# A change to a kernel

A Trainium2 kernel in raw Bass. Each change is traced through the code before it is run; then its result is given, and at the end why.

## The inputs

From the reference program:

~~~python
D_MODEL = 1024
BATCH = 1
SEQ = 128
DEPTH = 2
DEC_BATCH = 1
DEC_SEQ = 512
PAST_LEN = 128
GRID_W = 64
N_MOD = 9
D_FF = 2816
H_MLA = 8
QK_NOPE = 64
ROPE_DIM = 32
V_HD = 64
Q_LORA = 256
KV_LORA = 128
D_MLA = H_MLA * V_HD
MLA_SCALE = (QK_NOPE + ROPE_DIM) ** -0.5
H_RWKV = 4
RWKV_HD = 64
D_RWKV = H_RWKV * RWKV_HD
LORA_WA = 64
LORA_G = 128
RWKV_COLS = 3 * D_RWKV + 4 * LORA_WA + LORA_G
DECAY_SCALE = 0.6065306597126334
RWKV_GN_EPS = 64e-5
H_RET = 4
RET_DK = 64
RET_DV = 64
D_RET = H_RET * RET_DV
RET_CHUNK = 128
RET_COLS = 2 * H_RET * RET_DK + 3 * D_RET
RET_GN_EPS = 1e-5
D_MIX = D_MLA + D_RWKV + D_RET
IN_COLS = Q_LORA + KV_LORA + ROPE_DIM + RWKV_COLS + RET_COLS
ROPE_BASE = 10000.0
Q_BLOCK = 128
NORM_EPS = 1e-6
kernel_name = 'hybrid_mla_rwkv7_retention_prefix_dit_step'
_drawn_inputs = setup_inputs
def setup_inputs(seed: int = 0) -> dict:
    key = jax.random.key(seed)
    keys = jax.random.split(key, 40)
    counter = [0]
    def nk():
        kk = keys[counter[0]]
        counter[0] += 1
        return kk
    def nrm(shape, s=1.0):
        return s * jax.random.normal(nk(), shape, jnp.float32)
    def gain(shape):
        return 1.0 + nrm(shape, 0.05)
    rwkv_off = jnp.array([0.0, 0.0, 0.0, 0.0, 0.85, 1.0, 0.0, 1.0], jnp.float32)[None, :, None]
    rwkv_sc = jnp.array([0.5, 0.5, 0.5, 0.5, 0.05, 0.05, 0.1, 0.05], jnp.float32)[None, :, None]
    return {
        'x_prompt': nrm((BATCH, SEQ, D_MODEL)),
        'x_sample': nrm((DEC_BATCH, DEC_SEQ, D_MODEL)),
        'cache_mla_ckv': nrm((DEC_BATCH, DEPTH, PAST_LEN, KV_LORA)),
        'cache_mla_krope': nrm((DEC_BATCH, DEPTH, PAST_LEN, ROPE_DIM)),
        'state_rwkv': nrm((DEC_BATCH, DEPTH, 2, H_RWKV, RWKV_HD, RWKV_HD), 0.5),
        'state_ret': nrm((DEC_BATCH, DEPTH, 2, H_RET, RET_DK, RET_DV), 0.5),
        'c': nrm((DEC_BATCH, D_MODEL)),
        'c_ctx': nrm((D_MODEL,)),
        'norm_g': gain((DEPTH, 6, D_MODEL)),
        'w_mod': nrm((DEPTH, D_MODEL, N_MOD * D_MODEL), D_MODEL ** -0.5),
        'b_mod': nrm((DEPTH, N_MOD * D_MODEL), 0.02),
        'ffn_wi': nrm((DEPTH, 2, D_MODEL, 2 * D_FF), D_MODEL ** -0.5),
        'ffn_wo': nrm((DEPTH, 2, D_FF, D_MODEL), D_FF ** -0.5),
        'w_in': nrm((DEPTH, D_MODEL, IN_COLS), D_MODEL ** -0.5),
        'w_out': nrm((DEPTH, D_MIX, D_MODEL), D_MIX ** -0.5),
        'mla_norm_q': gain((DEPTH, Q_LORA)),
        'mla_norm_kv': gain((DEPTH, KV_LORA)),
        'mla_wq_up': nrm((DEPTH, Q_LORA, H_MLA * (QK_NOPE + ROPE_DIM)), Q_LORA ** -0.5),
        'mla_wkv_up': nrm((DEPTH, KV_LORA, H_MLA * (QK_NOPE + V_HD)), KV_LORA ** -0.5),
        'rwkv_mu': jax.random.uniform(nk(), (DEPTH, RWKV_COLS), jnp.float32),
        'rwkv_vec': rwkv_off + rwkv_sc * nrm((DEPTH, 8, D_RWKV)),
        'rwkv_lora_up': nrm((DEPTH, 4, LORA_WA, D_RWKV), 0.5 * LORA_WA ** -0.5),
        'rwkv_g_up': nrm((DEPTH, LORA_G, D_RWKV), LORA_G ** -0.5),
        'ret_gn': gain((DEPTH, 2, D_RET)),
    }
def setup_inputs(seed=0):
    import zlib
    import numpy as np
    out = dict(_drawn_inputs(seed))
    spreads = {}
    factors = {'cache_mla_ckv': 2.959, 'cache_mla_krope': 5.228, 'state_rwkv': 12.058, 'mla_norm_q': 8.0}
    for name, (base, spread) in spreads.items():
        noise = np.random.default_rng([zlib.crc32(name.encode()), seed]).standard_normal(out[name].shape)
        drawn = base * np.exp(spread * noise) if base else spread * noise
        out[name] = __import__('jax').numpy.asarray(drawn.astype(out[name].dtype))
    for name, factor in factors.items():
        out[name] = (out[name] * factor).astype(out[name].dtype)
    return out
~~~

## The kernel

This version passes the check below. Parts that the changes do not touch are left out, as marked.

~~~python
from contextlib import ExitStack
import numpy as np
import concourse.bass as bass
from concourse import mybir
F32 = mybir.dt.float32
F32R = mybir.dt.float32r
ALU = mybir.AluOpType
ACT = mybir.ActivationFunctionType
AX = mybir.AxisListType.X
P = 128
D = 1024
KD = D // P
DEPTH = 2
LAT, CTX, PAST = 512, 128, 128
TOK = LAT + CTX
NT = TOK // P
NL = LAT // P
D_FF = 2816
NF = D_FF // P
H_MLA, NOPE, ROPE, VHD = 8, 64, 32, 64
# ... lines 21 to 30 left out
SUBS = ("ffn", "mix", "ffn")
# ... lines 32 to 52 left out
LOW_SLOT = {"ffn": (10, 11, 13), "mix": (7, 8, 8)}
CUT_SLOT = {"ffn": (12, 14), "mix": (6, 7)}
GATE_SLOT = {"ffn": (5, 6, 7, 8), "mix": (4, 4, 5, 5)}
# ... lines 56 to 61 stand in the diff
def rw_col(t):
    return 1 + P * t if t < NL else 2 + LAT
C_GQ, C_GKV, C_MU, C_V4, C_V5, C_V6, C_AB, C_N = 0, 2, 3, 12, 14, 16, 18, 22
KK_BANK = (1, 3)
STATE_BANK = (7, 5, 7)
def flip(c):
    return 4 * (c % 2)
def wa_bank(c, d):
    return 6 + d if c == 0 else (5 + 2 * d) ^ flip(c - 1)
# ... lines 71 to 83 left out
        self.at, self.end = start, start + size
# ... lines 85 to 89 left out
def build(nc, i, o):
    ctx = ExitStack()
    with ctx:
        base = (nc.sbuf_base + 127) // 128 * 128
        whole = Fixed(base, nc.sbuf_usable_end - base)
        def place(name, shape, at, dt=F32):
# ... lines 96 to 167 left out
        PS = ctx.enter_context(nc.psum_tensor("PS", [P, 8, 512], F32))
# ... lines 169 to 181 left out
        s_mm = sem("mod_multiplied")
# ... lines 183 to 309 left out
        sml = keep("sml", [P, 40])
        half = keep("half", [P, 8])
# ... lines 312 to 315 left out
        mla_o = place("mla_o", [P, NT, 512], at_mz)
# ... lines 317 to 332 left out
        Pm = keep("Pm", [P, 2, TOK], rb)
        PT = keep("PT", [P, 2, TOK], rb)
# ... lines 335 to 338 left out
        mx = keep("mx", [P, 40], rb)
        nb = keep("nb", [P, 40], rb)
        rsum = keep("rsum", [P, 40], rb)
        rinv = keep("rinv", [P, 40], rb)
# ... lines 343 to 390 left out
        kk = keep("kk", [P, 2, RWW], rb)
# ... lines 392 to 403 left out
        X = [keep(f"X{d}", [P, NH, P], rq) for d in range(2)]
# ... lines 405 to 432 left out
        GN = ((yc, sqg, gst), (yc2, sqg2, gst2))
        S = {}
        def stage(name, per):
            S[name] = Stage(ctx.enter_context(nc.semaphore(name)), per)
        def series(name, per, *names):
            s_ = ctx.enter_context(nc.semaphore(name))
            for turn, one in enumerate(names):
                S[one] = Stage(s_, per, turn, len(names))
# ... lines 441 to 449 left out
        for name, per in (("rs_q", 3), ("kr", 3), ("kr_all", 1), ("kr_rest", 3), ("q_mm", 8), ("q_top", 8),
                          ("q_rope", 24), ("k_mm", 4), ("k_even", 4), ("k_odd", 4), ("v_mm", 6),
                          ("v_out", 6), ("s_mm", 40), ("p_exp", 40), ("pv", 40)):
            stage(name, per)
        series("probs_turned", 40, "p_T5", "p_T")
        series("probs_turned_out", 40, "pt5", "pt")
        series("squares_gained", 1, "sq_qkv", "q_gained")
        series("mean_squares", 1, "ms_q", "ms_kv")
        series("kv_latent", 1, "rc_kv", "ckv")
        series("kv_sums", 1, "ss_qkv", "rt_kv")
        series("cached_kv", 1, "co_T", "co")
        series("row_maxima", 40, "s_max", "s_bias")
        series("attended", 5, "r_inv", "o_out")
        for name, per in (("rot_mm", 4), ("rot_sin", 4), ("rot_cos", 4), ("roped", 4), ("kt_T", 5), ("kt_out", 5),
                          ("v_decayed", 5), ("kv_mm", 5), ("kv_out", 5), ("ret_chain", 12), ("rs_mm", 5), ("rs_masked", 5),
                          ("q_decayed", 4), ("ro_mm", 5), ("ret_in", 2)):
            stage(name, per)
        for name, per in (("gn_sq", 10), ("gn_scaled", 10), ("g_silu", 1), ("g_gain", 5)):
            stage(name, per)
        series("gated", 5, "g_mul", "ret_o")
        series("gn_statistics", 10, "gn_sum", "gn_mean", "gn_centred")
        stage("gn_ss", 10)
        series("gn_rstd", 10, "gn_ms", "gn_rs")
        for name, per in (("mix_constants", 5), ("nbr_sum", 9), ("own_part", 9), ("shifted", 9), ("kk_inv", 4), ("lora_act", 2)):
            stage(name, per)
        series("chunk_tensor", 5, "wa_mm", "cs_mm", "tok_T")
        series("chunk_scalar", 5, "w_tanh", "a_tanh", "decays", "p_inv", "alpha_tok", "kappa_tok")
        series("chunk_vector", 5, "w_bias", "w_sig", "a_sig", "pc", "alpha", "rho", "b_a", "beta", "rk", "beta_tok", "v_tok",
               "bv")
        series("chunk_gpsimd", 5, "kd_a", "kd", "kd_sum", "kappa")
        series("solve_products", 5, "lb_mm0", "lb_mm1", "lk_mm0", "lk_mm1", "lv_mm0", "lv_mm1")
        series("masked_products", 5, "lm40", "lm41")
        series("chunk_rows_out", 5, "lb0", "lb1", "lko0", "lko1")
# ... lines 483 to 489 stand in the diff
        stage("t10", 30)
        stage("t11", 30)
        series("solve_results", 5, "gh_mm0", "gh_mm1", "fin_mm0", "fin_mm1", "yl_mm0", "yl_mm1")
        series("gh_out", 5, "gh0", "gh1")
        series("yl", 5, "yl_out0", "yl_out1")
        series("n", 5, "n_out0", "n_out1")
        series("mt_rg", 4, "mt_out0", "rg_out0", "mt_out1", "rg_out1")
        for d in range(2):
            for name, per in (("x", 50), ("xt", 10), ("dx_mm", 25)):
                stage(name + str(d), per)
        for name, per in (("gate_mm", 5), ("gate_out", 5), ("cols_T", 6), ("cols_out", 6)):
            stage(name, per)
        series("states", 3, "st_mm", "st_out")
        series("latent_y", 4, "y_mm", "y_sum")
        series("all_columns", 2, "all_T", "all_out")
        series("rwkv_finish", 5, "y_dirs", "y_gain", "y_bonus", "rwkv_o")
        def until(eng, l, name, k):
            if S[name].per * l + k > 0:
                eng.wait_ge(S[name].sem, S[name].value(l, k))
        def PP(bank, at, n):
            return PSF[:, bank * 512 + at:bank * 512 + at + n]
        def mix_tables(sp, l):
# ... lines 512 to 514 left out
            for dst, src in ((cosm[:], i["cosm"]), (sinm[:], i["sinm"]), (wk[:], i["wk"][l]), (wv[:], i["wv"][l]),
                             (ckvT[:, 0:PAST], i["ckvc"][l]), (krT[0:ROPE, 0:PAST], i["krc"][l])):
                sp.dma_start(dst, src).then_inc(S["mla_tables"].sem, 16)
        def mix_sync(sp, l):
# ... lines 519 to 522 left out
            for dst, src in ((permT[:], i["permT"]), (dmask[:], i["dmask"]), (xi[:], i["xi"]), (zeta[:], i["zeta"]),
                             (gch[:], i["gch"]), (rgn[:], i["rgn"][l]),
                             (Rall[:, 0, 0, :, :], i["st_ret"][l][:, 0]), (Rall[:, NL - 1, 1, :, :], i["st_ret"][l][:, 1])):
                sp.dma_start(dst, src).then_inc(S["ret_tables"].sem, 16)
            until(sp, l, "q_rope", 24)
            until(sp, l, "co", 1)
            for dst, src in ((cosr[:], i["cosr"]), (sinr[:], i["sinr"])):
                sp.dma_start(dst, src).then_inc(S["ret_tables"].sem, 16)
# ... lines 531 to 536 left out
            for dst, src in ((v01[:], i["v01"][l]), (upw[:], i["upw"][l]), (upa[:], i["upa"][l]), (hsel[:], i["hsel"]),
                             (tri[:], i["tri"]), (lvl[:], i["lvl"])):
                sp.dma_start(dst, src).then_inc(S["lora_tables"].sem, 16)
            until(sp, l, "ret_o", 5)
            for dst, src in ((id64[:], i["id64"]), (mask2[:], i["mask2"])):
                sp.dma_start(dst, src).then_inc(S["rwkv_tables"].sem, 16)
            until(sp, l, "o_out", 5)
            until(sp, l, "mix_stored", 48)
            for dst, src in ((STa[:, 0, 0, :, :], i["st_rwkv"][l][:, 0]),
                             (STa[:, NL - 1, 1, :, :], i["st_rwkv"][l][:, 1])):
                sp.dma_start(dst, src).then_inc(S["rwkv_states"].sem, 16)
            until(sp, l, "wa_mm", 5)
            until(sp, l, "w_bias", 5)
            for dst, src in ((gup[:], i["gup"][l]), (v7[:], i["v7"][l])):
                sp.dma_start(dst, src).then_inc(S["finish_tables"].sem, 16)
# ... lines 552 to 555 left out
        def split(bank, rows=P):
            return ((0, 384, PSF[0:rows, bank * 512 + P:bank * 512 + 512]),
                    (384, TOK, PSF[0:rows, bank * 512 + 512:bank * 512 + 768]))
        def mix_squares(pe, l):
            until(pe, l, "sq_qkv", 1)
            pe.wait_ge(s_me, MOD_FIRST + 1 + MOD_STAGES.index(3 * l + 1))
# ... lines 562 to 568 left out
        def mix_tensor(pe, l):
# ... lines 570 to 575 left out
            def vals(kt, bank):
                pe.matmul(PS[:, bank, :], ckvT[:, kt * P:(kt + 1) * P], wv[:], start=True, stop=True)\
# ... lines 578 to 596 left out
            for kt in range(1, 4):
                vals(kt, 2 + kt)
# ... lines 599 to 605 left out
            vals(4, 2)
            until(pe, l, "v_out", 2)
            vals(5, 3)
# ... lines 609 to 615 stand in the diff
                else:
                    until(pe, l, "v_out", 6)
                    query_out(1)
# ... lines 619 to 627 left out
                    for a, z, dst in split(b):
                        mm = pe.matmul(dst, q, KT[0:96, h, a:z], start=True, stop=True)
                else:
# ... lines 631 to 637 stand in the diff
                    pe.transpose(PP(2 * (x_ % 2), 0, P), Pm[:, x_ % 2, 4 * P:5 * P], ident[:]).then_inc(S["p_T5"].sem, 1)
                for kt in range(4 if t < NL else 1):
# ... lines 640 to 655 stand in the diff
            def rotate(f):
                if f:
                    until(pe, l, "rot_sin", f)
# ... lines 659 to 673 left out
            def kv(t):
# ... lines 675 to 678 left out
                for h in range(NH):
                    ft, pr = divmod(h, 2)
# ... lines 681 to 695 left out
            def ret_out(t):
# ... lines 697 to 703 left out
                for d in range(2):
                    for h in range(NH):
                        for at in (slice(0, 64), slice(64, P)):
                            mm = pe.matmul(dst(d, h)[at], Sm[:, h, d, at], retv[:, t, h * HD:(h + 1) * HD],
                                           start=(d == 0 and h < 2), stop=(t == NL and d == 1 and h >= 2))
                if t < NL:
                    for d in range(2):
                        for h in range(NH):
                            ft, pr = divmod(h, 2)
                            r = slice(pr * HD, (pr + 1) * HD)
# ... lines 714 to 716 left out
            def beside(x_):
# ... lines 718 to 720 left out
                if x_ == 5:
                    query_out(7)
                    pe.transpose(PS[:, 6, 0:P], ckvT[:, PAST + LAT:PAST + TOK], ident[:])
                    pe.transpose(PS[:, 6, P:P + ROPE], mz[0:ROPE, 3, LAT:TOK], ident[0:ROPE, 0:ROPE])\
# ... lines 725 to 731 left out
                if 0 <= x_ - OUT_STEP < 2 * NT:
                    t, part = divmod(x_ - OUT_STEP, 2)
                    if part == 0:
                        ret_scores(t)
                    else:
                        ret_out(t)
                if x_ == 30:
# ... lines 739 to 748 stand in the diff
            scores(1)
            for x_ in range(40):
                if x_ < 5:
                    if x_ in (1, 3):
# ... lines 753 to 764 left out
        def first_half_out(a_, l, q):
            n, j = 3 * l + 1, q % 2
            a_.wait_ge(s_in, u0(n) + q + 1)
            src = PP(3 * j, P, TOK)
            if q < 2 or q in (6, 7):
                dst = {0: mz[:, 0, :], 1: mz[:, 2, :], 6: rqk[:, 0, :], 7: rqk[:, 2, :]}[q]
                a_.activation(dst, src, ACT.Copy).then_inc(s_ea, 1)
            elif q < 8:
                f = {2: RW_R, 3: RW_K, 4: RW_V, 5: RW_ZW}[q]
                a_.activation(rwz[:, f, 1:1 + LAT], src[:, 0:LAT], ACT.Copy)
                a_.activation(rwz[:, f, 2 + LAT:2 + TOK], src[:, LAT:TOK], ACT.Copy).then_inc(s_ea, 1)
            elif q == 8:
                a_.activation(rwz[:, RW_ZG, 1:1 + 384], src[:, 0:384], ACT.Copy).then_inc(s_ea, 1)
# ... lines 778 to 783 left out
        def mix_scalar_ahead(a_, l, q):
# ... lines 785 to 790 left out
            if q == 7:
                until(a_, l, "sq_qkv", 1)
                for k in range(2):
                    m = a_.activation(mz[:, k, :], mz[:, k, :], ACT.Copy, scale=mcol[:, C_GQ + k:C_GQ + k + 1])
# ... lines 795 to 802 left out
        def mix_scalar(a_, l, first_cuts):
# ... lines 804 to 807 left out
            def vals(kt):
                until(a_, l, "v_mm", kt + 1)
                bank = (2, 3, 4, 5, 2, 3)[kt]
                a_.activation(V[:, kt, :], PS[:, bank, :], ACT.Copy).then_inc(S["v_out"].sem, 1)
# ... lines 812 to 817 left out
            for kt in range(4):
                vals(kt)
            top(0, 6)
            top(1, 0)
            vals(4)
# ... lines 823 to 837 stand in the diff
                    until(a_, l, "p_T5", x_ + 1)
                    a_.activation(PT[:, x_ % 2, 512:TOK], PP(2 * (x_ % 2), 0, P), ACT.Copy).then_inc(S["pt5"].sem, 1)
                until(a_, l, "p_T", x_ + 1)
                w = 512 if t < NL else P
                a_.activation(PT[:, x_ % 2, 0:w], PS[:, 4, 0:w], ACT.Copy).then_inc(S["pt"].sem, 1 if t < NL else 2)
            def beside(x_):
# ... lines 844 to 855 left out
                t, part = divmod(x_ - OUT_STEP - 2, 2)
                if part == 0 and 0 <= t < NT:
# ... lines 858 to 861 left out
                    lora_tanh(a_, l, RW_ZG)
                if x_ == 29:
                    key_squares(a_, l)
                if x_ == 32:
                    prep_scalar(a_, l, 0, 0)
                if x_ in (35, 36):
                    prep_scalar(a_, l, 0, x_ - 34)
            until(a_, l, "rs_q", 3)
            probs(0)
            for x_ in range(40):
                if x_ < 5:
                    top(x_ + 3, 6)
# ... lines 874 to 891 left out
        def gn_square(a_, l, x_):
# ... lines 893 to 895 left out
            yc_, sqg_, _ = GN[x_ // NT]
            a_.activation(sqg_[:, x_ % 2, :], yc_[:, x_ % 2, :], ACT.Square).then_inc(S["gn_sq"].sem, 1)
        def second_half_out(v_, l, q):
# ... lines 899 to 908 left out
            elif q < 8:
# ... lines 910 to 912 left out
                v_.tensor_copy(rwz[:, f, 2 + LAT:2 + TOK], lo_[:, P:2 * P]).then_inc(s_eb, 1)
            elif q == 8:
                v_.tensor_copy(rwz[:, RW_ZG, 1 + 384:1 + LAT], PS[:, 3 * j + 1, 0:P])
                v_.tensor_copy(rwz[:, RW_ZG, 2 + LAT:2 + TOK], PS[:, 3 * j + 1, P:2 * P]).then_inc(s_eb, 1)
            else:
                dst = retv if q == 11 else gts[:, :, (q - 9) * 256:(q - 8) * 256]
                v_.tensor_copy(dst[:, 2:5, :], PP(3 * j + 1, 0, 768).rearrange("p (t n) -> p t n", t=3)).then_inc(s_eb, 1)
        def gn_stats(v_, l, x_, src):
            yc_, _, gst_ = GN[x_ // NT]
            sl = x_ % 2
            v_.reduce_sum(gst_[:, sl, 0, :].rearrange("p (q r) -> p q r", r=2), src, AX).then_inc(S["gn_sum"].sem, 1)
# ... lines 924 to 930 left out
        def gn_squares(v_, l, x_):
            _, sqg_, gst_ = GN[x_ // NT]
# ... lines 933 to 935 left out
        def gn_scale(v_, l, x_):
            yc_, _, gst_ = GN[x_ // NT]
# ... lines 938 to 941 left out
        def mix_vector_ahead(v_, l, q):
# ... lines 943 to 946 left out
            if q == 9:
# ... lines 948 to 950 left out
                v_.tensor_scalar(rtmp[:], PP(6, P, TOK), 1.0 / KVL, NORM_EPS, ALU.mult, ALU.add).then_inc(S["ms_kv"].sem, 1)
# ... lines 952 to 962 left out
        def mix_vector(v_, l, first_cuts):
# ... lines 964 to 986 left out
            v_.tensor_copy(KT[64:96, 0:2, :], krT[0:32, :].unsqueeze(1).broadcast_to([32, 2, PAST + TOK]))\
                .then_inc(S["kr_all"].sem, 1)
            q_rope(0, 6)
# ... lines 990 to 1008 stand in the diff
                if f >= 2:
                    mm_("roped", f - 1)
                v_.tensor_tensor(rot[:, f % 2, :], PP(6, P, TOK), sinr[:], ALU.mult).then_inc(S["rot_sin"].sem, 1)
# ... lines 1012 to 1024 left out
            def masked(t):
# ... lines 1026 to 1028 left out
                for pr in range(2):
                    m = v_.tensor_tensor(Sm[:, pr:NH:2, :, :],
                                         PS[:, 6 + pr, 0:256].rearrange("p (f n) -> p f n", f=2).unsqueeze(2)
                                         .broadcast_to([P, 2, 2, P]), dmask[:, pr:NH:2, :, :], ALU.mult)
# ... lines 1033 to 1043 left out
            def beside(x_):
# ... lines 1045 to 1057 left out
                t, part = divmod(x_ - OUT_STEP, 2)
                if part == 0 and 0 <= t < NT:
                    masked(t)
                if part == 0 and 0 < t <= NT:
                    gn_squares(v_, l, t - 1)
                if part == 1 and 0 <= t < NT:
# ... lines 1064 to 1066 left out
                    gn_stats(v_, l, t, PS[:, 6:8, 0:256].rearrange("p r (q v) -> p q r v", v=HD))
                if part == 1 and 0 < t < NT:
                    finish(t - 1)
# ... lines 1070 to 1086 stand in the diff
                    zg_sigmoid(v_, l)
            until(v_, l, "rs_q", 3)
            row_max(0)
            row_max(1)
# ... lines 1091 to 1102 stand in the diff
            until(po, l, "gn_ss", x_ + 1)
            po.tensor_scalar(gst_[:, x_ % 2, 2, :], gst_[:, x_ % 2, 2, :], 1.0 / HD, eps, ALU.mult, ALU.add)\
                .then_inc(S["gn_ms"].sem, 1)
            until(po, l, "gn_ms", x_ + 1)
            po.tensor_tensor(gst_[:, x_ % 2, 3, :], gst_[:, x_ % 2, 2, :], powe[:], ALU.pow).then_inc(S["gn_rs"].sem, 1)
        def mix_gpsimd(po, l):
            until(po, l, "ms_q", 1)
            po.tensor_tensor(sml[:, 8:8 + NT], sml[:, 0:NT], powe[:, 0:NT], ALU.pow).then_inc(S["rs_q"].sem, 1)
            until(po, l, "rs_q", 1)
            po.tensor_scalar(sml[:, 16:16 + NT], sml[:, 8:8 + NT], MLA_SCALE, None, ALU.mult).then_inc(S["rs_q"].sem, 2)
# ... lines 1113 to 1115 left out
            for hp in range(1, 4):
                until(po, l, "kr_rest", hp - 1)
                po.tensor_copy(KT[64:96, 2 * hp:2 * hp + 2, :],
                               krT[0:32, :].unsqueeze(1).broadcast_to([32, 2, PAST + TOK])).then_inc(S["kr_rest"].sem, 1)
# ... lines 1120 to 1123 left out
            def decayed(t):
                if t >= 2:
                    until(po, l, "kv_mm", t - 1)
                po.tensor_tensor(vz[:, t % 2, :, :, :],
                                 retv[:, t, :].rearrange("p (h v) -> p h v", v=HD).unsqueeze(2)
                                 .broadcast_to([P, NH, 2, HD]),
                                 zeta[:].unsqueeze(3).broadcast_to([P, NH, 2, HD]), ALU.mult)\
                    .then_inc(S["v_decayed"].sem, 1)
            def q_decayed(t):
                if t >= 2:
                    until(po, l, "ro_mm", t - 1)
                po.tensor_tensor(qxi[t % 2][:], rqk[:, 0:2, t * P:(t + 1) * P].unsqueeze(1).broadcast_to([P, 2, 2, P]),
# ... lines 1136 to 1175 left out
        def shift_gpsimd(po, l):
# ... lines 1177 to 1180 left out
            po.tensor_scalar(half[:, 0:4], mcol[:, C_AB:C_AB + 4], 0.5, None, ALU.mult).then_inc(S["mix_constants"].sem, 1)
            po.tensor_scalar(sml[:, 32:34], mcol[:, C_V5:C_V5 + 2], -1.0, 1.0, ALU.mult, ALU.add)\
# ... lines 1183 to 1186 left out
            po.memset(rwz[:, :, 1 + LAT:2 + LAT], 0.0)
            po.memset(rwz[:, :, RWW - 2:RWW], 0.0).then_inc(S["mix_constants"].sem, 1)
        def key_sums(pe, l):
            until(pe, l, "kk_sq", 1)
            until(pe, l, "lora_tables", 96)
            until(pe, l, "gn_centred", 5)
            for t in range(NT):
                for ft in range(2):
# ... lines 1195 to 1208 stand in the diff
            mm.then_inc(S["kk_back"].sem, 1)
        def prep_tensor(pe, l, c, part):
            cols = slice(rw_col(c), rw_col(c) + P)
            if part == 0:
# ... lines 1213 to 1220 left out
                for d in range(2):
                    r, bank = rows(d), wa_bank(c, d)
                    pe.matmul(PS[:, bank, 0:DR], rwz[r, RW_ZW, cols], upw[r, :], start=True, stop=True)
                    for ft in range(2):
                        mm = pe.matmul(PS[:, bank, DR + ft * P:DR + (ft + 1) * P], upa[r, ft * P:(ft + 1) * P],
                                       rwz[r, RW_ZA, cols], start=True, stop=True)
                mm.then_inc(S["wa_mm"].sem, 1)
            elif part == 1:
                until(pe, l, "w_sig", c + 1)
                if c == 0:
                    until(pe, l, "a_tanh", 1)
                if c:
                    until(pe, l, "lko0", c)
                for d in range(2):
                    for ft in range(2):
                        mm = pe.matmul(PS[:, cs_bank(c) + d, ft * 256:(ft + 1) * 256],
                                       sgw[:, d * DR + ft * P:d * DR + (ft + 1) * P], tri[:, d, :], start=True,
                                       stop=True)
                mm.then_inc(S["cs_mm"].sem, 1)
            elif part == 2:
                until(pe, l, "alpha", c + 1)
                until(pe, l, "kappa", c + 1)
# ... lines 1243 to 1249 stand in the diff
                        pe.transpose(PS[:, side_bank(c, 0), at], E[c % 2][:, d, ft, 0, :], ident[:])
                        pe.transpose(PS[:, side_bank(c, 2), at], kd[:, d, ft, :], ident[:])
            else:
                until(pe, l, "beta", c + 1)
                until(pe, l, "rk", c + 1)
                for d in range(2):
                    for ft in range(2):
                        at = slice((2 * d + ft) * P, (2 * d + ft + 1) * P)
                        pe.transpose(PS[:, side_bank(c, 1), at], ab[:, d, ft, :], ident[:])
                for ft in range(2):
                    pe.transpose(PS[:, side_bank(c, 3), ft * P:(ft + 1) * P], rwz[:, RW_V + ft, cols], ident[:])
# ... lines 1261 to 1263 left out
        def rwkv_tensor(pe, l):
            def prep(c, part):
                prep_tensor(pe, l, c, part)
            def inner(c, which, d):
                s = c % 2
                src, name = ((ab, "lb"), (kd, "lk"))[which]
# ... lines 1270 to 1275 left out
                else:
                    until(pe, l, "o_out", 5)
# ... lines 1278 to 1549 left out
        def mix_turn(pe, l, t):
# ... lines 1551 to 1557 left out
            for k in range(KD):
                src = mla_o[:, t, k * P:(k + 1) * P] if k < 4 else Yls[:, t, (k - 4) * P:(k - 3) * P] if k < 6 \
# ... lines 1560 to 1573 left out
        def prep_scalar(a_, l, c, part):
            s = c % 2
            if part == 0:
                if c:
                    for d in range(2):
                        until(a_, l, f"lb_mm{d}", c)
                    until(a_, l, "tok_T", c)
                until(a_, l, "w_bias", c + 1)
                a_.activation(sgw[:], sgw[:], ACT.Tanh, scale=0.5).then_inc(S["w_tanh"].sem, 1)
                for d in range(2):
                    for ft in range(2):
                        q = 2 * d + ft
                        m = a_.activation(ab[:, d, ft, :], PS[:, wa_bank(c, d), DR + ft * P:DR + (ft + 1) * P], ACT.Tanh,
                                          bias=half[:, q:q + 1], scale=0.5)
                m.then_inc(S["a_tanh"].sem, 1)
            elif part == 1:
                until(a_, l, "cs_mm", c + 1)
                if c >= 2:
                    for d in range(2):
                        until(a_, l, f"rg_out{d}", c - 1)
                        until(a_, l, f"fin_mm{d}", c - 1)
                if c == 0:
                    until(a_, l, "ret_o", 5)
                m = a_.activation(E[s][:].rearrange("p d f e t -> p (d f e t)"), PP(cs_bank(c), 0, 1024), ACT.Exp)
                m.then_inc(S["decays"].sem, 1)
            elif part == 2:
                if c:
                    until(a_, l, "kappa", c)
                    until(a_, l, "beta", c)
                a_.activation(Pinv[:].rearrange("p d f t -> p (d f) t"),
                              PP(cs_bank(c), 0, 1024).rearrange("p (q e t) -> p q e t", q=4, e=2)[:, :, 1, :],
                              ACT.Exp, scale=-1.0).then_inc(S["p_inv"].sem, 1)
            else:
                until(a_, l, "tok_T", c + 1)
                if c >= 2:
                    for d in range(2):
                        until(a_, l, f"gh_mm{d}", c - 1)
                        until(a_, l, f"fin_mm{d}", c - 1)
                for d in range(2):
                    m = a_.activation(R[s][d][:, :, 0:HD],
                                      PS[:, side_bank(c, 0), d * DR:(d + 1) * DR].rearrange("p (h k) -> p h k", h=NH), ACT.Copy)
                m.then_inc(S["alpha_tok"].sem, 1)
                a_.activation(kptok[:, s, :, :], PS[:, side_bank(c, 2), :].rearrange("p (d n) -> p d n", d=2), ACT.Copy)\
                    .then_inc(S["kappa_tok"].sem, 1)
        def rwkv_scalar(a_, l, first_cuts):
# ... lines 1619 to 1623 left out
            def beside(lv):
# ... lines 1625 to 1628 left out
                if 0 <= t < 3:
# ... lines 1630 to 1634 left out
                    cols = slice(t * P, (t + 1) * P)
# ... lines 1636 to 1726 left out
        def key_inverses(v_, l):
            until(v_, l, "kk_inv", 2)
            v_.tensor_scalar(kn[:], kn[:], 1e-12, None, ALU.add).then_inc(S["kk_inv"].sem, 1)
            until(v_, l, "kk_inv", 3)
# ... lines 1731 to 1739 stand in the diff
        def level_packs(v_, l):
            until(v_, l, "four", 1)
            for d in range(2):
                v_.reduce_sum(packed[:, d, :, :], lvl[:, 1 - d, 2:5, :].rearrange("p l (j c) -> p l c j", c=QUAD), AX)
            v_.reduce_sum(stack32, ident[:].rearrange("p (j c) -> p c j", c=QUAD), AX).then_inc(S["packed"].sem, 1)
# ... lines 1745 to 1747 left out
        def prep_vector(v_, l, c, part):
            mm_ = lambda name, k: until(v_, l, name, k)
            s = c % 2
            cols = slice(rw_col(c), rw_col(c) + P)
            bc = lambda t: t.unsqueeze(1).broadcast_to([P, 2, 2, P])
            if part == 0:
# ... lines 1754 to 1760 left out
                for d in range(2):
                    at = slice(d * DR, (d + 1) * DR)
                    m = v_.tensor_tensor(sgw[:, at], PS[:, wa_bank(c, d), 0:DR], v01[:, at], ALU.add)
                m.then_inc(S["w_bias"].sem, 1)
            elif part == 1:
                mm_("w_tanh", c + 1)
                v_.tensor_scalar(sgw[:], sgw[:], 0.5, 0.5, ALU.mult, ALU.add).then_inc(S["w_sig"].sem, 1)
                mm_("a_tanh", c + 1)
                v_.tensor_scalar(ab[:], ab[:], 0.5, 0.5, ALU.mult, ALU.add).then_inc(S["a_sig"].sem, 1)
            elif part == 2:
# ... lines 1771 to 1776 left out
            elif part == 3:
# ... lines 1778 to 1781 left out
                v_.tensor_tensor(ab[:], ab[:], bc(kk[:, :, cols]), ALU.mult).then_inc(S["b_a"].sem, 1)
# ... lines 1783 to 1975 left out
        def rwkv_gpsimd(po, l):
            until(po, l, "mix_constants", 5)
            until(po, l, "lora_tables", 96)
            def prep(c):
                cols = slice(rw_col(c), rw_col(c) + P)
# ... lines 1981 to 2044 left out
        def mod_fold(dve, p, slot, z):
# ... lines 2046 to 2051 left out
            dve.reduce_sum(mred[:, slot:slot + 2, z, :],
                           mturn.rearrange("p (u b k) -> p u b k", u=2, k=QUAD), AX).then_inc(s_mr, 1)
        def mod_write(dve, k, first, m):
            dve.wait_ge(s_mm, 2 * MOD_FIRST + k + 1)
            dve.tensor_tensor(modc[:, MOD_UNIT * first:MOD_UNIT * (first + m), :].rearrange("p (u m) z -> p u m z", u=m),
                              PS[:, 7, 0:2 * MOD_UNIT * m].rearrange("p (u z m) -> p u m z", u=m, z=2),
                              bmod[:, MOD_UNIT * first:MOD_UNIT * (first + m)].rearrange("p (u m) -> p u m", u=m)
                              .unsqueeze(3).broadcast_to([P, m, MOD_UNIT, 2]), ALU.add).then_inc(s_me, 1)
# ... lines 2060 to 2069 left out
        def _(sp):
            for dst, src in ((csil, i["ccol"]), (ident, i["ident"]), (bmod, i["bmod"]), (ngc, i["ngc"])):
                sp.dma_start(dst[:], src).then_inc(s_const, 16)
            def load_wi(n, unit, j):
                l, s = divmod(n, 3)
                src = i["win"][l] if SUBS[s] == "mix" else i["wi"][2 * l + s // 2]
# ... lines 2076 to 2078 left out
                sp.dma_start(wi[:, j, :, :].rearrange("p k n -> p (k n)"),
                             src[bass.ds(unit, 1)].rearrange("a p n -> p (a n)")).then_inc(s_wi[j], 16)
# ... lines 2081 to 2100 left out
            def load_wo(n, b):
                l, s = divmod(n, 3)
                src = i["wout"][l] if SUBS[s] == "mix" else i["wo"][2 * l + s // 2]
# ... lines 2104 to 2108 left out
                sp.dma_start(wo[:, V % 2, :, :].rearrange("p k n -> p (k n)"),
                             src[b % 2][OUT_ORDER[SUBS[s]][(b // 2) % OUT_UNITS[SUBS[s]]]]).then_inc(s_wo[V % 2], 16)
            load_wi(0, 1, 1)
            sp.dma_start(x[:, 3:NT, :], i["x"][:, 3:NT, :]).then_inc(s_x1, 16)
            for n in SUBN:
# ... lines 2114 to 2128 left out
                S_ = slots(n)
# ... lines 2130 to 2149 left out
        def _(pe):
# ... lines 2151 to 2255 left out
            def out_slot(n, b):
                S_ = slots(n)
                g, u, half = b // S_, b % S_ // 2, b % 2
# ... lines 2259 to 2300 left out
            for n in SUBN:
# ... lines 2302 to 2328 left out
                S_ = slots(n)
# ... lines 2330 to 2346 left out
        def _(act_):
# ... lines 2348 to 2352 left out
            def square_x(n, t):
# ... lines 2354 to 2358 left out
                act_.activation(out, x[:, t, :], ACT.Square, accum_out=stat[:, 0, t:t + 1]).then_inc(s_sq, 1)
            def h_lower(n, t):
# ... lines 2361 to 2366 left out
                for k in range(4):
                    a = act_.activation(h32[:, t % 2, k, :], PS[:, turn_bank(n, t), k * P:(k + 1) * P], ACT.Identity,
                                        bias=modc[:, shift + k, z:z + 1], scale=affA[:, k, z:z + 1])
# ... lines 2370 to 2394 left out
            def cut_a(n, b):
                S_ = slots(n)
# ... lines 2397 to 2410 left out
            def square_y(n, t):
                act_.wait_ge(s_y, 5 * n + t + 1)
                both = PSF[:, OUT_BANK[t] * 512:(OUT_BANK[t] + 2) * 512]
                act_.activation(both, both, ACT.Square, accum_out=stat[:, 2, t:t + 1]).then_inc(s_ysq, 1)
# ... lines 2415 to 2421 left out
            def sum_high(n, m):
# ... lines 2423 to 2430 left out
                if m == 3:
                    act_.wait_ge(s_mm, 2 * MOD_FIRST + MOD_STAGES.index(n) + 1)
# ... lines 2433 to 2483 left out
            def gate_row_out(n, g):
                z, half = divmod(g, 2)
# ... lines 2486 to 2501 left out
            for n in SUBN:
# ... lines 2503 to 2552 left out
                S_ = slots(n)
# ... lines 2554 to 2594 left out
        def _(dve):
            dve.memset(ones[:], 1.0).then_inc(s_one, 1)
            dve.wait_ge(s_const, 16 * 4)
            dve.reduce_sum(fold[:], ident[:].rearrange("p (a f) -> p f a", f=QUAD), AX).then_inc(s_one, 1)
# ... lines 2599 to 2601 left out
            def mod_add(M):
                dve.wait_ge(s_mm, 2 * M + 2)
                dve.tensor_tensor(modc[:, MOD_UNIT * M:MOD_UNIT * (M + 1), :],
                                  PS[:, 6 + M % 2, 0:2 * MOD_UNIT].rearrange("p (m z) -> p m z", z=2),
                                  bmod[:, MOD_UNIT * M:MOD_UNIT * (M + 1)].unsqueeze(2)
                                  .broadcast_to([P, MOD_UNIT, 2]), ALU.add).then_inc(s_me, 1)
# ... lines 2608 to 2657 left out
            def cut_a(n, b):
                S_ = slots(n)
# ... lines 2660 to 2689 left out
            def sum_low(n, m):
                dve.wait_ge(s_sh, 4 * fast_before(n) + m)
                src = sums[(m - 1) % 2]
# ... lines 2693 to 2807 left out
            for n in SUBN:
# ... lines 2809 to 2846 left out
                S_ = slots(n)
# ... lines 2848 to 2891 left out
        def _(pool):
# ... lines 2893 to 2924 left out
            def gate_diagonals(n):
                pool.wait_ge(s_gc, 2 * n + 2)
                for g in range(4):
                    z, half = divmod(g, 2)
# ... lines 2929 to 2963 left out
def mix_layouts(a, r):
# ... lines 2965 to 3007 left out
    tiles = lambda v: v.reshape(DEPTH, -1, P).transpose(0, 2, 1)
# ... lines 3009 to 3019 left out
        ft, rws = h // 2, slice((h % 2) * HD, (h % 2 + 1) * HD)
# ... lines 3021 to 3088 left out
~~~

## The check

Each version is built for the chip and then run in the instruction-level simulator with its race detector on. The run must end, and the outputs must be finite and agree with the reference within bounds. A version can fail by a data race, a semaphore race, a deadlock, NaN or inf, wrong values, a read of memory that it has not written, or a refusal by the build. The simulator fills memory that was never written with NaN and refuses most reads of bytes that still belong to an earlier tile.

## Change 1, to the kernel above

~~~diff
--- before.py
+++ after.py
@@ -56,6 +56,13 @@
 OUT_ORDER = {"ffn": tuple(range(NF // 2)), "mix": (0, 1, 3, 2)}
 LOAD_SLOT = {"ffn": 6, "mix": 3}
 ROT_STEP, TURN_STEP, OUT_STEP = 9, 14, 20
+LAT_STEPS = [(t, h) for t in range(NL) for h in range(H_MLA)]
+STEPS = LAT_STEPS[:H_MLA]
+for _h in range(H_MLA):
+    STEPS += LAT_STEPS[H_MLA + 2 * _h:H_MLA + 2 * _h + 2] + [(NL, _h)]
+STEPS += LAT_STEPS[3 * H_MLA:]
+TILE_END = {t: max(n for n, (u, _) in enumerate(STEPS) if u == t) + 1 for t in range(NT)}
+OUT_TILES = sorted(TILE_END, key=lambda t: TILE_END[t])
 RW_R, RW_K, RW_V, RW_ZW, RW_ZA, RW_ZG = 0, 2, 4, 6, 7, 8
 NRW = 9
 RWW = 644
@@ -483,7 +490,7 @@
         series("chunk_masks", 5, "lk0", "lk1", "lbm0", "lbm1", "lkm0", "lkm1")
         series("level_tables", 1, "four", "packed", "zg_sig")
         series("key_sums", 1, "kk_sq", "kk_ss")
-        series("keys_normed", 2, "kk_back", "kk")
+        series("keys_normed", 3, "kk_back", "kk")
         series("horner", 15, "b_mm0", "b_mm1")
         series("lak_v", 5, "lv0", "lv1")
         series("level_lx", 25, "t1_mm0", "t1_mm1")
@@ -609,7 +616,7 @@
             query_out(0)
             query(2, 6)
             def scores(x_):
-                t, h = divmod(x_, H_MLA)
+                t, h = STEPS[x_]
                 if x_ >= 2:
                     until(pe, l, "p_exp", x_ - 1)
                     until(pe, l, "pt5", x_ - 1)
@@ -631,7 +638,7 @@
                     mm = pe.matmul(PP(b, P, P), q, KT[0:96, h, PAST + LAT:], start=True, stop=True)
                 mm.then_inc(S["s_mm"].sem, 1)
             def turn(x_):
-                t = x_ // H_MLA
+                t = STEPS[x_][0]
                 until(pe, l, "p_exp", x_ + 1)
                 until(pe, l, "pt", x_)
                 if t < NL:
@@ -640,16 +647,17 @@
                     mm = pe.transpose(PP(4, kt * P, P), Pm[:, x_ % 2, kt * P:(kt + 1) * P], ident[:])
                 mm.then_inc(S["p_T"].sem, 1 if t < NL else 2)
             def values(x_):
-                t, h = divmod(x_, H_MLA)
+                t, h = STEPS[x_]
                 until(pe, l, "pt", x_ + 1)
-                if t and h == 0:
-                    until(pe, l, "o_out", t)
+                if 0 < t < NL and h == 0:
+                    until(pe, l, "o_out", OUT_TILES.index(t - 1) + 1)
                 nk = 5 if t < NL else 1
                 for kt in range(nk):
                     for half in range(2):
                         at = slice(half * 64, (half + 1) * 64)
-                        mm = pe.matmul(PS[at, 5, h * VHD:(h + 1) * VHD],
-                                       PT[:, x_ % 2, kt * P + half * 64:kt * P + (half + 1) * 64],
+                        dst = PS[at, 5, h * VHD:(h + 1) * VHD] if t < NL else \
+                            PS[at, 1 + h // 4 * 2, 256 + h % 4 * VHD:256 + (h % 4 + 1) * VHD]
+                        mm = pe.matmul(dst, PT[:, x_ % 2, kt * P + half * 64:kt * P + (half + 1) * 64],
                                        V[:, kt if t < NL else 5, h * VHD:(h + 1) * VHD], start=(kt == 0),
                                        stop=(kt == nk - 1))
                 mm.then_inc(S["pv"].sem, 1)
@@ -739,10 +747,8 @@
                     key_sums(pe, l)
                 if x_ == 31:
                     prep_tensor(pe, l, 0, 0)
-                if x_ == 32:
-                    key_norms(pe, l, range(NL))
-                if x_ == 34:
-                    key_norms(pe, l, (NL,))
+                if x_ in (33, 34, 36):
+                    key_norms(pe, l, (33, 34, 36).index(x_))
                 if x_ == 35:
                     prep_tensor(pe, l, 0, 1)
             scores(0)
@@ -823,15 +829,16 @@
             vals(5)
             top(2, 6)
             def probs(x_):
-                t = x_ // H_MLA
+                t, h = STEPS[x_]
+                c = H_MLA * t + h
                 until(a_, l, "s_bias", x_ + 1)
                 if x_ >= 2:
                     until(a_, l, "p_T", x_ - 1)
                 w = TOK if t < NL else P
-                a_.activation(Pm[:, x_ % 2, 0:w], PP(2 * (x_ % 2), P, w), ACT.Exp, bias=nb[:, x_:x_ + 1],
-                              scale=sml[:, 16 + t:17 + t], accum_out=rsum[:, x_:x_ + 1]).then_inc(S["p_exp"].sem, 1)
+                a_.activation(Pm[:, x_ % 2, 0:w], PP(2 * (x_ % 2), P, w), ACT.Exp, bias=nb[:, c:c + 1],
+                              scale=sml[:, 16 + t:17 + t], accum_out=rsum[:, c:c + 1]).then_inc(S["p_exp"].sem, 1)
             def pt(x_):
-                t = x_ // H_MLA
+                t = STEPS[x_][0]
                 if x_ >= 2:
                     until(a_, l, "pv", x_ - 1)
                 if t < NL:
@@ -990,19 +997,27 @@
             q_rope(1, 0)
             q_rope(2, 6)
             def row_max(x_):
-                t = x_ // H_MLA
+                t, h = STEPS[x_]
+                c = H_MLA * t + h
                 mm_("s_mm", x_ + 1)
-                v_.reduce_max(mx[:, x_:x_ + 1], PP(2 * (x_ % 2), P, TOK if t < NL else P), AX).then_inc(S["s_max"].sem, 1)
+                v_.reduce_max(mx[:, c:c + 1], PP(2 * (x_ % 2), P, TOK if t < NL else P), AX).then_inc(S["s_max"].sem, 1)
                 mm_("s_max", x_ + 1)
-                v_.tensor_scalar(nb[:, x_:x_ + 1], mx[:, x_:x_ + 1], sml[:, 16 + t:17 + t], -1.0, ALU.mult, ALU.mult)\
+                v_.tensor_scalar(nb[:, c:c + 1], mx[:, c:c + 1], sml[:, 16 + t:17 + t], -1.0, ALU.mult, ALU.mult)\
                     .then_inc(S["s_bias"].sem, 1)
             def out(t):
-                mm_("pv", 8 * (t + 1))
+                mm_("pv", TILE_END[t])
                 v_.reciprocal(rinv[:, 8 * t:8 * t + 8], rsum[:, 8 * t:8 * t + 8]).then_inc(S["r_inv"].sem, 1)
-                mm_("r_inv", t + 1)
-                v_.tensor_tensor(mla_o[:, t, :].rearrange("p (h v) -> p h v", v=VHD),
-                                 PS[:, 5, :].rearrange("p (h v) -> p h v", v=VHD),
-                                 rinv[:, 8 * t:8 * t + 8].unsqueeze(2).broadcast_to([P, H_MLA, VHD]), ALU.mult)\
+                mm_("r_inv", OUT_TILES.index(t) + 1)
+                if t < NL:
+                    v_.tensor_tensor(mla_o[:, t, :].rearrange("p (h v) -> p h v", v=VHD),
+                                     PS[:, 5, :].rearrange("p (h v) -> p h v", v=VHD),
+                                     rinv[:, 8 * t:8 * t + 8].unsqueeze(2).broadcast_to([P, H_MLA, VHD]), ALU.mult)\
+                        .then_inc(S["o_out"].sem, 1)
+                    return
+                v_.tensor_tensor(mla_o[:, t, :].rearrange("p (b h v) -> p b h v", b=2, v=VHD),
+                                 PS[:, 1:4:2, 256:512].rearrange("p b (h v) -> p b h v", v=VHD),
+                                 rinv[:, 8 * t:8 * t + 8].rearrange("p (b h) -> p b h", b=2).unsqueeze(3)
+                                 .broadcast_to([P, 2, H_MLA // 2, VHD]), ALU.mult)\
                     .then_inc(S["o_out"].sem, 1)
             def rope_sin(f):
                 mm_("rot_mm", f + 1)
@@ -1070,17 +1085,19 @@
                 if x_ == 30:
                     key_roots(v_, l)
                 if x_ == 31:
-                    key_inverses(v_, l)
                     prep_vector(v_, l, 0, 0)
                     finish(NT - 1)
                 if x_ == 32:
-                    keys_normed(v_, l, 0)
+                    key_inverses(v_, l)
+                if x_ in (33, 35):
+                    keys_normed(v_, l, x_ // 2 - 16)
                 if x_ == 34:
                     prep_vector(v_, l, 0, 1)
-                if x_ == 35:
-                    keys_normed(v_, l, 1)
-                if x_ in (36, 37):
-                    prep_vector(v_, l, 0, x_ - 34)
+                if x_ == 36:
+                    prep_vector(v_, l, 0, 2)
+                if x_ == 37:
+                    keys_normed(v_, l, 2)
+                    prep_vector(v_, l, 0, 3)
                 if x_ == 38:
                     level_packs(v_, l)
                 if x_ == 39:
@@ -1091,12 +1108,13 @@
             for x_ in range(40):
                 if x_ < 5:
                     q_rope(x_ + 3, 6)
-                if x_ and x_ % 8 == 0:
-                    out(x_ // 8 - 1)
+                for t in OUT_TILES:
+                    if x_ == TILE_END[t]:
+                        out(t)
                 if x_ + 2 < 40:
                     row_max(x_ + 2)
                 beside(x_)
-            out(4)
+            out(OUT_TILES[-1])
             rwkv_vector(v_, l, first_cuts)
         def gn_pool(po, l, x_, eps):
             gst_ = GN[x_ // NT][2]
@@ -1195,14 +1213,15 @@
                     at = 4 * t + 2 * ft
                     mm = pe.matmul(PS[:, 6, at:at + 2], kk[:, ft, rw_col(t):rw_col(t) + P], hsel[:], start=True, stop=True)
             mm.then_inc(S["kk_ss"].sem, 1)
-        def key_norms(pe, l, tiles):
-            if tiles[0] == 0:
+        def key_norms(pe, l, part):
+            if part:
+                until(pe, l, "kk", part)
+            else:
                 until(pe, l, "kk_inv", 4)
-            else:
-                until(pe, l, "kk", 1)
+                until(pe, l, "o_out", OUT_TILES.index(NL) + 1)
             for ft in range(2):
-                for t in tiles:
-                    bank, at = (KK_BANK[ft], t * P) if t < NL else (KK_BANK[0], ft * P)
+                for t in range(2 * part, min(2 * part + 2, NT)):
+                    bank, at = KK_BANK[ft], 256 + t % 2 * P
                     for h in (2 * ft, 2 * ft + 1):
                         mm = pe.matmul(PS[rows(h), bank, at:at + P], kn[:, 4 * t + h:4 * t + h + 1].broadcast_to([P, HD]),
                                        ident[:], start=True, stop=True)
@@ -1243,7 +1262,7 @@
                 until(pe, l, "decays", c + 1)
                 until(pe, l, "p_inv", c + 1)
                 if c == 0:
-                    until(pe, l, "kk", 2)
+                    until(pe, l, "kk", 3)
                 for d in range(2):
                     for ft in range(2):
                         at = slice((2 * d + ft) * P, (2 * d + ft + 1) * P)
@@ -1731,9 +1750,10 @@
             v_.reciprocal(kn[:], kn[:]).then_inc(S["kk_inv"].sem, 1)
         def keys_normed(v_, l, part):
             until(v_, l, "kk_back", part + 1)
-            cols = slice(rw_col(0), rw_col(0) + LAT) if part == 0 else slice(rw_col(NL), rw_col(NL) + P)
+            width = 2 * P if part < 2 else P
+            cols = slice(rw_col(2 * part), rw_col(2 * part) + width)
             for ft in range(2):
-                src = PS[:, KK_BANK[ft], :] if part == 0 else PS[:, KK_BANK[0], ft * P:(ft + 1) * P]
+                src = PS[:, KK_BANK[ft], 256:256 + width]
                 m = v_.scalar_tensor_tensor(out=kk[:, ft, cols], in0=rwz[:, RW_K + ft, cols],
                                             scalar=mcol[:, C_V4 + ft:C_V4 + ft + 1], in1=src, op0=ALU.mult, op1=ALU.mult)
             m.then_inc(S["kk"].sem, 1)
~~~

### Trace

1. Hunks in order.
 - `STEPS`, `TILE_END`, `OUT_TILES`: a new attention step order and tables over it.
 - `keys_normed`: `per` goes from 2 to 3.
 - `scores`, `turn`: `t`, `h` come from `STEPS`.
 - `values`: the `o_out` wait is reworked; context output goes to banks 1 and 3, columns 256 to 511, not bank 5.
 - PE `beside`: `key_norms` at 33, 34, 36.
 - - `probs`, `row_max`: columns of `mx`, `nb`, `rsum` indexed by `c = 8t + h`; `pt` takes `t` from `STEPS`.
 - `out`: waits by `TILE_END`; the context tile reads banks 1 and 3.
 - DVE `beside`: `key_inverses` at 32, `keys_normed` at 33, 35, 37, prep parts at 34, 36, 37.
 - DVE loop: calls `out(t)` at `TILE_END[t]`.
 - `key_norms`, `prep_tensor`, `keys_normed`: three rounds in columns 256 to 511 of banks 1 and 3.

2. Tables by hand. Steps 0..7 are tile 0. Trip `_h` adds two latent steps and one context step, so context h = 0..7 sits at 10, 13, 16, 19, 22, 25, 28, 31. Tile 1 ends with step 18, tile 2 with step 30, and tile 3 is 32..39. Hence `TILE_END` = {0:8, 1:19, 2:31, 3:40, 4:32} and `OUT_TILES` = [0, 1, 2, 4, 3]. That makes 40 steps, as the 40-count stages need.

3. Do the doubled increments survive interleaving? A latent step gives `pt5` +1 and `pt` +1; a context step gives `pt` +2. Every step adds 2, wherever it lies. The same holds for `p_T5` and `p_T`. The totals stay 80.

4. Columns. Step 10 is (4, 0), so c = 32; `rsum[:, 32:33]` is read by `out(4)` as `rsum[:, 32:40]`. The writers are steps 10 to 31, and `out(4)` waits `pv` 32. For tile 1 (c 8..15) the wait is `pv` 19, after step 18. Each `pv` follows its `pt`, `p_T` and `p_exp`, so the sums exist.

5. Bank 5 reuse. Step 8 waits `o_out` 1, step 20 waits 2, step 32 waits 3, which is `out(2)`. DVE calls these at x 8, 19 and 31. `out(2)` at x = 31 needs `pv` 31, from values step 30. No cycle appears. `r_inv` uses index + 1, matching the actual call order 0, 1, 2, 4, 3.

6. Address footprint of the context output. Scores fill `PP(b, P, TOK)`, with b = 0 or 2: columns 128..511 of bank b and 0..255 of bank b+1. Heads 0..3 go to bank 1 at 256 + 64h, ending at 512; heads 4..7 go to bank 3 likewise. No bytes overlap. Each context product has `start` and `stop` both true, and the scores groups are single matmuls too, so clearing written bits over the bank loses no partial sum. The view `PS[:, 1:4:2, 256:512]` gives (2, 256), rearranged to (2, 4, 64); `rinv` gives (2, 4, 64) as well.

7. Key norms. Parts 0, 1, 2 cover tiles {0,1}, {2,3}, {4}. `keys_normed` widths are 256, 256, 128, starting at `rw_col` 1, 257 and 514. `x_ // 2 - 16` gives 0 for 33 and 1 for 35. `kk` 3 is the last count, and `prep_tensor` waits for it at part 2. DVE runs `prep_vector` part 3, the use of `kk` in `b_a`, after `keys_normed(2)`. For part 0, `kk_inv` 4 comes from DVE x = 32 and `o_out` 4 also from x = 32, so PE at 33 is fed. Counts close.

8. Do different columns suffice? The Trainium skill's PSUM page says that two engines on one bank and quadrant collide at disjoint columns too, so that PSUM must be guarded by bank. The prior code behaves accordingly: `scores` waits `pt5` of step x-2, although `p_T5` uses columns 0..127 and scores start at 128. So each new sharing of banks 1 and 3 needs an ordering edge.

9. Take `out(4)`, on DVE at x = 32. Before it DVE has done `row_max(33)`, in x = 31. It waits `pv` 32, then `r_inv` 4, then reads banks 1 and 3 on all partitions. After it comes `row_max(34)`. On PE, `scores(34)` is tile 3, h 2, latent: 384 columns in bank 0 and columns 0..255 of bank 1. Its printed waits are `p_exp` 33 and `pt5` 33, the exponentials and fifth-block copy of step 32.

10. Is `scores(34)` held behind `out(4)` indirectly? `p_exp` 33 needs `s_bias` 33, produced by `row_max(32)` in DVE x = 30. The ACT copy of step 32 follows `probs(33)` at the latest, which needs `s_bias` 34 from DVE x = 31. `values(32)`, if ahead of it on PE, waits `o_out` 3, which is `out(2)`, also x = 31. `w_bias` for `prep_scalar(0, 0)` comes from x = 31. All of these precede `out(4)`; none follows it. The first wait for `o_out` 4 is in `key_norms(0)` at PE step 33.

11. The PE loop body is left out, so the place of `scores(x_ + 2)` is checked both ways. If it follows `values(x_)`, `scores(33)` (banks 2 and 3) is issued after values 31, is also unordered with `out(4)` reading bank 3, and `scores(34)` likewise. If it precedes values, `pv` 32 covers `scores(33)`, but `scores(34)` in step 32 stays unordered with the read of bank 1. Under either order a TensorE write and a VectorE read of bank 1 have no edge.

12. Other sharings. `values(10)` writes bank 1; if `scores(12)` is issued first, `row_max(12)` reads bank 1 beside it. `keys_normed(0)` reads banks 1 and 3 at DVE x = 33, after `row_max(35)`; `scores(36)` writes bank 1 and is ordered only if `key_norms(1)`, which waits `kk` 1, stands before it. These depend on the unprinted order. `keys_normed(2)` follows `row_max(39)`, so no scores remain.

13. Weighing. Step order, counts, indices, written bits and shapes are sound, and no wait cycle shows. The exposed place is banks 1 and 3 shared by column halves, worst at `out(4)` against `scores(34)`, where no printed line closes it in either PE order. Values would be right by address, so the expected failure is a PSUM bank conflict; an escape would need an edge in the left-out lines or a detector that looks at bytes only.

Verdict before the run: it fails with a data race (chance of passing: 33 in 100).

### Result

The version failed with a data race.

~~~text
PsumBankConflict: PSUM bank conflict (core 0): DVE READ(PS) and the earlier PE WRITE(PS) both use PSUM bank 1, partitions 0-31, and nothing orders them: the earlier instruction is PE instruction #4214 and engine DVE is only synchronized with PE instructions through #4206.
Prior Instruction I-5964 :  PE Matmult wait:S[probs_turned_out]>=22 out=[dt.float32@PS_set+768:[[4096, 64], [1, 64]]] in=[dt.float32@V_145_set+2560:[[3072, 128], [1, 64]], dt.float32@PT_147_set:[[1280, 128], [1, 64]]] start_tensor_calc=True stop_tensor_calc=True tile_size=(128, 64) tile_position=(0, 0) 
Current Instruction I-30078 : DVE TensorReduce wait:S[s_mm]>=13 out=[dt.float32@mx_150_set+11:[[40, 128], [1, 1]]] in=[dt.float32@PS_set+128:[[4096, 128], [1, 640]]] op=AluOpType.max axis=AxisListType.X  update:S[row_maxima]++1
~~~

## Trying a fix

Step 12 found it: PE #4214 is `values(10)` at `PS_set+768`, bank 1; DVE's `S[s_mm]>=13` read is `row_max(12)`, synchronized only through #4206. Each context write, context read and key round needs its own idle bank and an ordering edge.

~~~diff
--- before.py
+++ after.py
@@ -491,5 +491,5 @@
         series("level_tables", 1, "four", "packed", "zg_sig")
         series("key_sums", 1, "kk_sq", "kk_ss")
-        series("keys_normed", 3, "kk_back", "kk")
+        series("keys_normed", NT, "kk_back", "kk")
         series("horner", 15, "b_mm0", "b_mm1")
         series("lak_v", 5, "lv0", "lv1")
@@ -620,4 +620,6 @@
                 if x_ >= 2:
                     until(pe, l, "p_exp", x_ - 1)
+                    if x_ >= 36:
+                        until(pe, l, "kk", x_ - 35)
                     until(pe, l, "pt5", x_ - 1)
                 else:
@@ -650,4 +652,6 @@
                 t, h = STEPS[x_]
                 until(pe, l, "pt", x_ + 1)
+                if t == NL:
+                    until(pe, l, "p_exp", x_ + 2)
                 if 0 < t < NL and h == 0:
                     until(pe, l, "o_out", OUT_TILES.index(t - 1) + 1)
@@ -657,5 +661,5 @@
                         at = slice(half * 64, (half + 1) * 64)
                         dst = PS[at, 5, h * VHD:(h + 1) * VHD] if t < NL else \
-                            PS[at, 1 + h // 4 * 2, 256 + h % 4 * VHD:256 + (h % 4 + 1) * VHD]
+                            PS[at, 3 - 2 * (x_ % 2), 256 + h // 2 * VHD:256 + (h // 2 + 1) * VHD]
                         mm = pe.matmul(dst, PT[:, x_ % 2, kt * P + half * 64:kt * P + (half + 1) * 64],
                                        V[:, kt if t < NL else 5, h * VHD:(h + 1) * VHD], start=(kt == 0),
@@ -748,8 +752,8 @@
                 if x_ == 31:
                     prep_tensor(pe, l, 0, 0)
-                if x_ in (33, 34, 36):
-                    key_norms(pe, l, (33, 34, 36).index(x_))
                 if x_ == 35:
                     prep_tensor(pe, l, 0, 1)
+                if 33 <= x_ < 33 + NT:
+                    key_norms(pe, l, x_ - 33)
             scores(0)
             scores(1)
@@ -1003,4 +1007,6 @@
                 v_.reduce_max(mx[:, c:c + 1], PP(2 * (x_ % 2), P, TOK if t < NL else P), AX).then_inc(S["s_max"].sem, 1)
                 mm_("s_max", x_ + 1)
+                if x_ in (TILE_END[NL] + 1, TILE_END[NL] + 2):
+                    context_out(x_ - TILE_END[NL] - 1)
                 v_.tensor_scalar(nb[:, c:c + 1], mx[:, c:c + 1], sml[:, 16 + t:17 + t], -1.0, ALU.mult, ALU.mult)\
                     .then_inc(S["s_bias"].sem, 1)
@@ -1009,15 +1015,20 @@
                 v_.reciprocal(rinv[:, 8 * t:8 * t + 8], rsum[:, 8 * t:8 * t + 8]).then_inc(S["r_inv"].sem, 1)
                 mm_("r_inv", OUT_TILES.index(t) + 1)
-                if t < NL:
-                    v_.tensor_tensor(mla_o[:, t, :].rearrange("p (h v) -> p h v", v=VHD),
-                                     PS[:, 5, :].rearrange("p (h v) -> p h v", v=VHD),
-                                     rinv[:, 8 * t:8 * t + 8].unsqueeze(2).broadcast_to([P, H_MLA, VHD]), ALU.mult)\
-                        .then_inc(S["o_out"].sem, 1)
-                    return
-                v_.tensor_tensor(mla_o[:, t, :].rearrange("p (b h v) -> p b h v", b=2, v=VHD),
-                                 PS[:, 1:4:2, 256:512].rearrange("p b (h v) -> p b h v", v=VHD),
-                                 rinv[:, 8 * t:8 * t + 8].rearrange("p (b h) -> p b h", b=2).unsqueeze(3)
-                                 .broadcast_to([P, 2, H_MLA // 2, VHD]), ALU.mult)\
+                v_.tensor_tensor(mla_o[:, t, :].rearrange("p (h v) -> p h v", v=VHD),
+                                 PS[:, 5, :].rearrange("p (h v) -> p h v", v=VHD),
+                                 rinv[:, 8 * t:8 * t + 8].unsqueeze(2).broadcast_to([P, H_MLA, VHD]), ALU.mult)\
                     .then_inc(S["o_out"].sem, 1)
+            def context_out(e):
+                at = 8 * NL
+                mm_("pv", TILE_END[NL] - 1 + e)
+                if e == 0:
+                    v_.reciprocal(rinv[:, at:at + 8], rsum[:, at:at + 8]).then_inc(S["r_inv"].sem, 1)
+                mm_("r_inv", OUT_TILES.index(NL) + 1)
+                m = v_.tensor_tensor(mla_o[:, NL, :].rearrange("p (h e v) -> p h e v", e=2, v=VHD)[:, :, e, :],
+                                     PS[:, 3 - 2 * e, 256:512].rearrange("p (h v) -> p h v", v=VHD),
+                                     rinv[:, at:at + 8].rearrange("p (h e) -> p h e", e=2)[:, :, e].unsqueeze(2)
+                                     .broadcast_to([P, H_MLA // 2, VHD]), ALU.mult)
+                if e:
+                    m.then_inc(S["o_out"].sem, 1)
             def rope_sin(f):
                 mm_("rot_mm", f + 1)
@@ -1090,6 +1101,6 @@
                 if x_ == 32:
                     key_inverses(v_, l)
-                if x_ in (33, 35):
-                    keys_normed(v_, l, x_ // 2 - 16)
+                if 33 <= x_ < 33 + NT:
+                    keys_normed(v_, l, x_ - 33)
                 if x_ == 34:
                     prep_vector(v_, l, 0, 1)
@@ -1097,5 +1108,4 @@
                     prep_vector(v_, l, 0, 2)
                 if x_ == 37:
-                    keys_normed(v_, l, 2)
                     prep_vector(v_, l, 0, 3)
                 if x_ == 38:
@@ -1109,5 +1119,5 @@
                 if x_ < 5:
                     q_rope(x_ + 3, 6)
-                for t in OUT_TILES:
+                for t in range(NL):
                     if x_ == TILE_END[t]:
                         out(t)
@@ -1214,16 +1224,16 @@
                     mm = pe.matmul(PS[:, 6, at:at + 2], kk[:, ft, rw_col(t):rw_col(t) + P], hsel[:], start=True, stop=True)
             mm.then_inc(S["kk_ss"].sem, 1)
-        def key_norms(pe, l, part):
-            if part:
-                until(pe, l, "kk", part)
+        def key_norms(pe, l, t):
+            until(pe, l, "p_exp", 35 + t)
+            if t:
+                until(pe, l, "kk", t)
             else:
                 until(pe, l, "kk_inv", 4)
                 until(pe, l, "o_out", OUT_TILES.index(NL) + 1)
             for ft in range(2):
-                for t in range(2 * part, min(2 * part + 2, NT)):
-                    bank, at = KK_BANK[ft], 256 + t % 2 * P
-                    for h in (2 * ft, 2 * ft + 1):
-                        mm = pe.matmul(PS[rows(h), bank, at:at + P], kn[:, 4 * t + h:4 * t + h + 1].broadcast_to([P, HD]),
-                                       ident[:], start=True, stop=True)
+                bank, at = KK_BANK[t % 2], 256 + ft * P
+                for h in (2 * ft, 2 * ft + 1):
+                    mm = pe.matmul(PS[rows(h), bank, at:at + P], kn[:, 4 * t + h:4 * t + h + 1].broadcast_to([P, HD]),
+                                   ident[:], start=True, stop=True)
             mm.then_inc(S["kk_back"].sem, 1)
         def prep_tensor(pe, l, c, part):
@@ -1263,5 +1273,5 @@
                 until(pe, l, "p_inv", c + 1)
                 if c == 0:
-                    until(pe, l, "kk", 3)
+                    until(pe, l, "kk", NT)
                 for d in range(2):
                     for ft in range(2):
@@ -1751,8 +1761,7 @@
         def keys_normed(v_, l, part):
             until(v_, l, "kk_back", part + 1)
-            width = 2 * P if part < 2 else P
-            cols = slice(rw_col(2 * part), rw_col(2 * part) + width)
+            cols = slice(rw_col(part), rw_col(part) + P)
             for ft in range(2):
-                src = PS[:, KK_BANK[ft], 256:256 + width]
+                src = PS[:, KK_BANK[part % 2], 256 + ft * P:256 + (ft + 1) * P]
                 m = v_.scalar_tensor_tensor(out=kk[:, ft, cols], in0=rwz[:, RW_K + ft, cols],
                                             scalar=mcol[:, C_V4 + ft:C_V4 + ft + 1], in1=src, op0=ALU.mult, op1=ALU.mult)
~~~

Context writes take the bank of the next step's scores, after `p_exp` x+2. Each half of the context output is read before that bank's `s_bias`, which holds later scores. Five key rounds use one idle bank each; `scores` 36 to 39 wait for `kk`. The counts close at 5. The main risks are a wait cycle through left-out `beside` order and a left-out `kk` wait that assumed wider rounds. Chance of passing: 69 in 100.

The patched version passed the check.

The run confirms that the patched version passes the check; it was not run on a chip. The patch cures the reported pair and keeps the interleaved `STEPS` order. The rule asks only for an order between two engines on one bank and quadrant, so an own idle bank for each access is this patch's choice and not a need. It adds waits: `values` of a context step waits for the next step's `p_exp`, and `scores` 36 to 39 wait for `kk`. No run tested the key-round or `context_out` hunks alone, so the need for each is not proven.

## Why change 1 failed

The rule is the one that step 8 takes from the Trainium skill's PSUM page: two engines on one bank and quadrant need an order, whatever the columns. That page measures this pairing, disjoint columns included, as a `PSUM_COLLISION` with wrong reads on trn2. Overlap in time would harm a chip run (not run). Before the change, bank 5 took every attention output, away from the scores, and `o_out` guarded its reuse.

The trace in hindsight. The verdict before the run was right. Step 8 decided it, and step 12 named the reported pair exactly, on condition that `scores(12)` is issued first; the message settles that order.

Step 13 put its weight on `out(4)` against `scores(34)`; the pair met first lay 22 steps earlier. Steps 11 and 12 rested on the left-out PE loop. In the failing version the `out(4)` pair has no printed edge in the order now known, but no run reported it, nor the `keys_normed(0)` doubt. The patched version orders both, with reads placed ahead of `s_bias` and with `kk` waits in `scores`; its pass does not show that either would have been reported. Step 11 is false where it calls `scores(33)` unordered with `out(4)` if it follows `values(31)`. `row_max(33)`, which step 9 itself places before `out(4)` on DVE, waits `s_mm` 34, so `scores(33)` is finished by then under either order.

To carry over. When a change places a new PSUM output in free columns of a bank that other engines already use, seek an ordering edge for every pair of accesses by two different engines on that bank and quadrant, starting at the first step that uses it. Of the producer's own instructions, a semaphore wait covers only those up to the increment, so a later write on the same queue is not covered.
